# A change to a kernel

A Trainium2 kernel in raw Bass. Each change is traced through the code before it is run; then its result is given, and at the end why.

## The inputs

From the reference program:

~~~python
D_MODEL = 1024
BATCH = 1
SEQ = 1024
DEPTH = 1
DEC_BATCH = 1
DEC_SEQ = 64
PAST_LEN = 512
CHUNK = 64
HEAD_DIM = 64
A_HEADS = 8
A_KV = 2
IDX_HEADS = 4
IDX_DIM = 64
TOPK_MAX = 256
Q_BLOCK = 128
B_HEADS = 8
B_KV = 2
WINDOW = 128
W_CHUNKS = WINDOW // CHUNK
A_WIDTH = A_HEADS * HEAD_DIM
B_WIDTH = B_HEADS * HEAD_DIM
N_BUCKETS = 32
MAX_DISTANCE = 1024
EPS = 1e-6
NEG = -1e30
COL_NAMES = ('a_q', 'a_k', 'a_v', 'a_z', 'i_q', 'i_k', 'i_w', 'b_q', 'b_k', 'b_v', 'b_z', 'g_a', 'g_b')
COL_SIZES = (A_WIDTH, A_KV * HEAD_DIM, A_KV * HEAD_DIM, A_WIDTH, IDX_HEADS * IDX_DIM, IDX_DIM, IDX_HEADS,
             B_WIDTH, B_KV * HEAD_DIM, B_KV * HEAD_DIM, B_WIDTH, D_MODEL, D_MODEL)
IN_WIDTH = sum(COL_SIZES)
kernel_name = 'hybrid_dsa_swa_stream_step'
_drawn_inputs = setup_inputs
def setup_inputs(seed: int = 0) -> dict:
    key = jax.random.key(seed)
    ks = jax.random.split(key, 22)
    f32 = jnp.float32
    def nrm(k, shape, s=1.0):
        return s * jax.random.normal(k, shape, f32)
    wc = min(WINDOW, PAST_LEN)
    return {
        'x_prompt': nrm(ks[0], (BATCH, SEQ, D_MODEL)),
        'x_sample': nrm(ks[1], (DEC_BATCH, DEC_SEQ, D_MODEL)),
        'cache_a_k': nrm(ks[2], (DEPTH, DEC_BATCH, PAST_LEN, A_KV, HEAD_DIM)),
        'cache_a_v': nrm(ks[3], (DEPTH, DEC_BATCH, PAST_LEN, A_KV, HEAD_DIM)),
        'cache_a_ik': nrm(ks[4], (DEPTH, DEC_BATCH, PAST_LEN, IDX_DIM)),
        'cache_b_k': nrm(ks[5], (DEPTH, DEC_BATCH, wc, B_KV, HEAD_DIM)),
        'cache_b_v': nrm(ks[6], (DEPTH, DEC_BATCH, wc, B_KV, HEAD_DIM)),
        'c_prompt': nrm(ks[7], (BATCH, D_MODEL)),
        'c_sample': nrm(ks[8], (DEC_BATCH, D_MODEL)),
        'norm_g': 1.0 + nrm(ks[9], (DEPTH, D_MODEL), 0.05),
        'w_ada': nrm(ks[10], (DEPTH, D_MODEL, 3 * D_MODEL), 0.5 * D_MODEL ** -0.5),
        'b_ada': nrm(ks[11], (DEPTH, 3 * D_MODEL), 0.01),
        'w_in': nrm(ks[12], (DEPTH, D_MODEL, IN_WIDTH), D_MODEL ** -0.5),
        'a_q_norm': 1.0 + nrm(ks[13], (DEPTH, HEAD_DIM), 0.05),
        'a_k_norm': 1.0 + nrm(ks[14], (DEPTH, HEAD_DIM), 0.05),
        'b_q_norm': 1.0 + nrm(ks[15], (DEPTH, HEAD_DIM), 0.05),
        'b_k_norm': 1.0 + nrm(ks[16], (DEPTH, HEAD_DIM), 0.05),
        'b_sinks': nrm(ks[17], (DEPTH, B_HEADS)),
        'rel_bias': nrm(ks[18], (N_BUCKETS, A_HEADS + B_HEADS), 0.5),
        'w_oa': nrm(ks[19], (DEPTH, A_WIDTH, D_MODEL), A_WIDTH ** -0.5),
        'w_ob': nrm(ks[20], (DEPTH, B_WIDTH, D_MODEL), B_WIDTH ** -0.5),
        'w_out': nrm(ks[21], (DEPTH, D_MODEL, D_MODEL), D_MODEL ** -0.5),
    }
def setup_inputs(seed=0):
    import zlib
    import numpy as np
    out = dict(_drawn_inputs(seed))
    spreads = {}
    factors = {'cache_a_k': 5.068,
     'cache_a_v': 3.998,
     'cache_a_ik': 4.492,
     'b_ada': 4.099,
     'a_q_norm': 8.0,
     'b_q_norm': 43.38,
     'b_sinks': 64.0,
     'rel_bias': 6.302}
    for name, (base, spread) in spreads.items():
        noise = np.random.default_rng([zlib.crc32(name.encode()), seed]).standard_normal(out[name].shape)
        drawn = base * np.exp(spread * noise) if base else spread * noise
        out[name] = jnp.asarray(drawn.astype(out[name].dtype))
    for name, factor in factors.items():
        out[name] = (out[name] * factor).astype(out[name].dtype)
    return out
~~~

## The kernel

This version passes the check below. Parts that the changes do not touch are left out, as marked.

~~~python
import concourse.bass as bass
from concourse import mybir
from contextlib import ExitStack
F32 = mybir.dt.float32
F32R = mybir.dt.float32r
BF16 = mybir.dt.bfloat16
I32 = mybir.dt.int32
ALU = mybir.AluOpType
ACT = mybir.ActivationFunctionType
AX = mybir.AxisListType
D = 1024
KD = D // 128
SEQ, DEC, PAST, WIN = 1024, 64, 512, 128
TOK = SEQ + DEC
NT = SEQ // 128 + 1
SAMPLE = NT - 1
HD = 64
CHUNK = 64
IDX_W = 4 * HD + HD + 4
NAT_W = 1536
CW = 512
GROUPS = [(0, 384), (384, 384), (768, 320)]
# ... lines 23 to 28 left out
def rows_of(t):
    return DEC if t == SAMPLE else 128
# ... lines 31 to 34 left out
def build_program(nc, t):
    ctx = ExitStack()
    with ctx:
        def at(name, shape, dt, offset):
            return nc.alloc_sbuf_tensor_at(name, shape, dt, offset=SBUF0 + offset)
        def sem(name):
            return ctx.enter_context(nc.semaphore(name))
        PS = ctx.enter_context(nc.psum_tensor("PS", [128, 8, 512], F32))
        def bank(b):
            return PS[:, b, :]
        HH = at("HH", [128, KD, TOK], F32R, 0)
        HL = at("HL", [128, KD, TOK], F32R, 34816)
        WB = 69632
# ... lines 48 to 50 left out
        XB = WB + 65536 + 8192
        XT = at("XT", [128, KD, TOK], F32, XB)
        IQT = at("IQT", [128, 4, TOK], F32R, XB)
        IKT = at("IKT", [128, 2, SEQ], F32R, XB + 17408)
        IKTS = at("IKTS", [128, 2, PAST + DEC], F32R, XB + 25600)
        STG2 = at("STG2", [128, 2, CW], F32, XB + 30208)
        STG = at("STG", [128, 3, CW], F32, XB)
# ... lines 58 to 60 left out
        SCB = XB + 34816
# ... lines 62 to 71 left out
        MROW = at("MROW", [2, 2 * D], F32, 61440)
        MROWG = at("MROWG", [2, D], F32, WB + 32768 + 24576)
        off = [SM]
        def small(name, shape, dt=F32):
            n = 1
            for s in shape[1:]:
                n *= s
            n *= 2 if dt == BF16 else 4
            h = at(name, shape, dt, off[0])
            off[0] += (n + 31) // 32 * 32
            return h
        IDF = small("IDF", [128, 128])
# ... lines 84 to 99 left out
        RT = small("RT", [128, NT])
        RY = small("RY", [128, NT])
        IW = small("IW", [128, NT, 4])
        GROW = small("GROW", [16, 128])
        M8 = small("M8", [128, 2, 8])
        NM = small("NM", [128, 2, 8])
# ... lines 106 to 112 stand in the diff
        SSQ = at("SSQ", [128, NT * 20], F32, off[0] + 9792)
        RVQ = at("RVQ", [128, NT * 20], F32, off[0])
        RIQ = at("RIQ", [128, NT * 20], I32, off[0] + 768)
        RTQ = at("RTQ", [128, NT * 20], F32, off[0] + 1536)
        RYQ = at("RYQ", [128, NT * 20], F32, XB + 23552)
# ... lines 118 to 120 left out
        KTA = at("KTA", [128, 2, 2, SEQ], F32R, 40960)
        KTAS = at("KTAS", [128, 2, 2, PAST + DEC], F32R, 57344)
        QKV = at("QKV", [128, 2, NAT_W], F32, WB)
        QS = at("QS", [128, 16, 2, HD], F32R, WB + 12288)
        KS = at("KS", [128, 4, 4, HD], F32R, WB + 20480)
        QT = [at("QT0", [128, 16, 128], F32R, WB + 24576), at("QT1", [128, 16, 128], F32R, WB + 65536)]
        BT0 = at("BT0", [128, 8, 128], F32, WB + 65536)
        VA0 = at("VA0", [128, 128], F32, SCB + 18432)
        KTB = at("KTB", [128, 2, 2, SEQ], F32R, 102400)
        KTBS = at("KTBS", [128, 2, 2, WIN + DEC], F32R, 118784)
        VA = at("VA", [128, 8, 128], F32, 121856)
# ... lines 132 to 144 stand in the diff
        ZH = at("ZH", [128, KD, TOK], F32R, 0)
        ZL = at("ZL", [128, KD, TOK], F32R, 34816)
        MH = at("MH", [128, KD, TOK], F32R, 69632)
        ML = at("ML", [128, KD, TOK], F32R, 104448)
        ZST = [at(f"ZST{g}", [128, KD, GROUPS[g][1]], F32, (WB, WB + 12288, 122880)[g]) for g in range(3)]
        WOH = [at("WOH0", [128, KD, 128], F32R, 135168), at("WOH1", [128, KD, 128], F32R, XB)]
        WOL = [at("WOL0", [128, KD, 128], F32R, 139264), at("WOL1", [128, KD, 128], F32R, XB + 4096)]
        ORAW = at("ORAW", [128, 2, KD, 128], F32, XB + 8192)
        GT = at("GT", [128, 3, 2, 384], F32, XB + 16384)
        TM = at("TM", [128, 2, 3, 384], F32, XB + 25600)
# ... lines 155 to 161 left out
        UQ = [at("UQ0", [128, 2, YW], F32, SCB + 16384), at("UQ1", [128, 2, YW], F32, off[0] + 8192)]
        URAW = [at(f"URAW{i}", [128, KD, YW], F32, XB + 8192 * i) for i in range(2)]
        XR = at("XR", [128, 3, YW], F32, 57344)
        YT = at("YT", [128, 3, YW], F32, 57344 + 3072)
        YO = at("YO", [128, 3, YW], F32, 57344 + 6144)
# ... lines 167 to 172 stand in the diff
        gated = nc.dram_tensor("gated", [2 * KD, 128], F32).ap()
        consts_in = sem("consts_in")
# ... lines 175 to 225 left out
        zt_in = sem("zt_in")
# ... lines 227 to 231 left out
        qs_lo = sem("qs_lo")
# ... lines 233 to 239 left out
        tr_pe = sem("tr_pe")
        tev_dve = sem("tev_dve")
        tev_act = sem("tev_act")
# ... lines 243 to 248 stand in the diff
        uq_in = [sem(f"uq_in{i}") for i in range(2)]
        az_hi = sem("az_hi")
# ... lines 251 to 254 left out
        g_in = [sem(f"g_in{i}") for i in range(3)]
# ... lines 256 to 270 left out
        for tt in range(2, NT):
# ... lines 272 to 275 left out
        for tt in range(NT):
# ... lines 277 to 279 left out
        def tcols(tt):
            return slice(128 * tt, 128 * tt + rows_of(tt))
# ... lines 282 to 296 left out
        STG_Q = [p - NT for p in range(NP)]
# ... lines 298 to 302 left out
            return (1, 1, 1, 1, 1, 0, 1, 0, 1)[p] if p < NT else (p - 7) % 4
        ITEMS = NT + PAST // 128
# ... lines 305 to 311 stand in the diff
            tt, br, _ = UNITS[u]
            return keys_b(tt) if br else keys_of(tt)
        S0, S1 = -23, NU + 9
        TP = {s: [] for s in range(S0, S1)}
        for s in range(S0, S1):
            if 0 <= s - 2 < NU:
                for j in range((unit_keys(s - 2) + 511) // 512):
                    TP[s].append(("P", s - 2, j))
        for tt in range(NT):
            base = 16 * (tt - 1)
            for j in range(4):
                TP[base + 9 + j].append(("Q", tt, j))
            for j in range(2):
# ... lines 325 to 332 stand in the diff
        assert all(TQ[n][1] == ("Q", 0, n) for n in range(EARLY_T))
        PREP0 = {16 * (tt - 1): tt for tt in range(NT)}
        CACHE_STEP = {16 * (2 + i): i for i in range(5)}
        LOAD_AT, NORM_AT, SPLIT_AT = -7, -5, 2
        def prep(s, after):
            return PREP0.get(s - after)
        def k_stores(tt):
# ... lines 340 to 348 stand in the diff
        def evacs(q):
            return EV[:q + 1].count("V"), EV[:q + 1].count("S")
        def wait_evacs(eng, q):
            v, a = evacs(q)
            if v:
                eng.wait_ge(tev_dve, v)
            if a:
                eng.wait_ge(tev_act, a)
        def wait_evac(eng, q):
            eng.wait_ge(tev_dve if EV[q] == "V" else tev_act, evacs(q)[EV[q] == "S"])
        def last_t(u):
            return TIDX[("P", u, (unit_keys(u) + 511) // 512 - 1)]
        def t_evac(eng, copy, x, done):
            q = TIDX[x]
            eng.wait_ge(tr_pe, q + 1)
            src = bank(4 + q % 2).rearrange("p (b n) -> p b n", b=4)
            if x[0] == "P":
# ... lines 366 to 374 stand in the diff
                    last = copy(dst[0:part, full, 0:r], src[0:part, full, 0:r])
            elif x[0] == "Q":
                if x[1] == 1:
                    eng.wait_ge(min_done, 8)
                if x[1] >= 2:
# ... lines 380 to 391 stand in the diff
                elif x[1] == SAMPLE:
                    dst = KTBS[:, :, :, WIN:WIN + DEC] if x[2] else KTAS[:, :, :, PAST:PAST + DEC]
                else:
                    dst = (KTB if x[2] else KTA)[:, :, :, tcols(x[1])]
                r = rows_of(x[1]) if x[0] == "K" else 128
                last = copy(dst, bank(4 + q % 2).rearrange("p (a b n) -> p a b n", a=2, b=2)[:, :, :, 0:r])
# ... lines 398 to 412 left out
        def _(sp):
# ... lines 414 to 421 left out
            def wada_load(k):
                sp.dma_start(WADA[k][:], t["w_ada"][128 * k:128 * (k + 1), :]).then_inc(wada_in[k], 16)
            def xn_load(tt):
                src = t["x_sample"] if tt == SAMPLE else t["x_prompt"][tcols(tt), :]
                sp.dma_start(XNAT[tt][0:rows_of(tt), :], src).then_inc(x_in[tt], 16)
            sp.dma_start(CS[:], t["c_cols"]).then_inc(c_in, 16)
            wada_load(0)
            for dst, src in ((IDF[:], t["ident"]), (NG[:], t["ng_cols"]),
                             (BADA[:], t["bada_cols"]), (RELB[:], t["rel_bias"]), (ONEH[:], t["onehot"]),
                             (GAM[:], t["gammas"]), (SINK[:], t["sinks"])):
                sp.dma_start(dst, src).then_inc(consts_in, 16)
# ... lines 433 to 447 left out
            for i in range(ITEMS):
                if i < NT:
                    r = rows_of(i)
                    sp.wait_ge(idx_evac, i + 1)
                    dst = t["sa_ik"] if i == SAMPLE else t["pa_ik"][tcols(i), :]
# ... lines 453 to 462 left out
            for p, (c, j, w) in enumerate(PIECES):
# ... lines 464 to 475 left out
                else:
                    b = 4 * (c - 4) + w[1]
                    g0, gn = GROUPS[w[2]]
# ... lines 479 to 481 left out
                if c == 3:
# ... lines 483 to 487 left out
                    elif j == 4:
                        sp.dma_start(btbd.rearrange("p h j -> h p j"), bass.AP(bvd.tensor, 8 * BIAS_L + 895, [[BIAS_L, 8], [-1, 128], [1, 256]])).then_inc(bias_out, 16)
                if c == NCH - 1 and j == 0:
# ... lines 491 to 495 left out
                    for tt in range(2):
                        sp.dma_start(QKV[:, tt, :], snat[tcols(tt), :]).then_inc(qkv_in[tt], 16)
                    for dst, src in ((t["pa_v"], snat[0:SEQ, 640:768]), (t["sa_v"], snat[SEQ:TOK, 640:768]),
# ... lines 499 to 502 left out
                        sp.dma_start(dst, src).then_inc(copy_out, 16)
                if c == NCH - 1 and j == 9:
# ... lines 505 to 508 left out
                    sp.dma_start(VA0[:], snat[0:128, 640:768]).then_inc(kva_in, 16)
                if c == NCH - 1 and j == 8:
                    sp.wait_ge(xn4_ready, 1)
                    sp.dma_start(t["pa_k"][tcols(0), :], XNB[:, 8:10, :]).then_inc(k_out, 16)
# ... lines 513 to 515 left out
            sp.dma_start(VB[:], vp[:, :, 1408:1536]).then_inc(kvb_in, 16)
            sp.dma_start(BTA[:, :, 768:1024], btad[:, :, 768:1024]).then_inc(kvc_in, 16)
            sp.dma_start(VA[:], vp[:, :, 640:768]).then_inc(kvc_in, 16)
            for dst, src in ((CK[:, 0:4, :], t["cache_ak"].rearrange("(n p) c -> p n c", p=128)), (CK[:, 4, :], t["cache_bk"]),
# ... lines 520 to 522 left out
                sp.dma_start(dst, src).then_inc(rest_in, 16)
# ... lines 524 to 534 left out
            def z_load(g):
                for i in range(2):
                    sp.wait_ge(att_out[i], 16 * min(3 * (g + 1), NT))
                g0, gn = GROUPS[g]
                sp.dma_start(ZST[g][:], att_v[:, :, g0:g0 + gn]).then_inc(z_in[g], 16)
            def g_load(i):
                j, g = OPROJ[i]
                g0, gn = GROUPS[g]
                for b in range(2):
                    sp.dma_start(GT[:, i % 3, b, 0:gn], gz[D * (1 + b) + 128 * j:D * (1 + b) + 128 * (j + 1), g0:g0 + gn]).then_inc(g_in[i % 3], 16)
            def early_loads():
                sp.wait_ge(qs_lo, NT)
                sp.wait_ge(tr_pe, TIDX[("K", SAMPLE, 1)] + 1)
                sp.wait_ge(k_out, 16 * k_stores(SAMPLE))
                sp.wait_ge(xn4_ready, NT)
                z_load(0)
# ... lines 551 to 553 left out
            for s in range(S0, S1):
                if s == NU - 14:
                    early_loads()
                if s == NU + 1:
                    sp.wait_ge(exp_done, NU)
                    g_load(0)
                if s == 10:
                    sp.dma_start(BTA[:, :, 0:768], btad[:, :, 0:768]).then_inc(bta_in, 16)
                tt = prep(s, LOAD_AT)
# ... lines 563 to 574 stand in the diff
                    if tt >= 1:
                        sp.wait_ge(xn4_ready, tt + 1)
                        dst = t["sa_k"] if tt == SAMPLE else t["pa_k"][tcols(tt), :]
                        sp.dma_start(dst, XNB[0:r, 8:10, :]).then_inc(k_out, 16)
                    if tt == SAMPLE:
# ... lines 580 to 592 stand in the diff
                if i >= 3:
                    sp.wait_ge(m_dve, i - 2)
                if i >= 1:
                    g_load(i)
                if i == 6:
                    for b in range(2):
                        sp.dma_start(GATE[:, b, :], bass.AP(gated.tensor, 128 * b, [[0, 128], [256, KD], [1, 128]])).then_inc(gate_in, 16)
# ... lines 600 to 611 left out
            def x_load(i):
# ... lines 613 to 617 left out
                src = t["x_sample"] if tt == SAMPLE else t["x_prompt"][tcols(tt), :]
                sp.dma_start(XR[0:rows_of(tt), i % 3, :], src[:, YW * c:YW * (c + 1)]).then_inc(xr_in[i % 3], 16)
# ... lines 620 to 623 left out
            for i in range(NYC * NT):
# ... lines 625 to 629 left out
                dst = t["y_sample"] if tt == SAMPLE else t["y_prompt"][tcols(tt), :]
                sp.dma_start(dst[:, YW * c:YW * (c + 1)], YO[0:rows_of(tt), i % 3, :]).then_inc(y_out[i % 3], 16)
# ... lines 632 to 636 left out
            sp.wait_ge(k_out, 16 * k_stores(SAMPLE))
# ... lines 638 to 642 left out
        def _(pool):
# ... lines 644 to 674 left out
            for p, (c, j, w) in enumerate(PIECES):
                if c == 1:
                    continue
                if w[0] == "z":
                    z = ZP.index(p)
                    q = STG_Q[p]
                    gn = GROUPS[w[2]][1]
                    pool.wait_ge(piece_ev, p + 1)
                    pool.wait_ge(stg_out[q % 3], 16 * (q // 3))
                    nc.gpsimd.tensor_tensor(STG[:, q % 3, 0:gn], ZS[:, z % 2, 0:gn], ZC[:, z % 2, 0:gn], ALU.mult).then_inc(z_pool, 1)
# ... lines 685 to 688 left out
            for s in range(S0, S1):
                tt = prep(s, NORM_AT)
                if tt is not None:
# ... lines 692 to 703 left out
                    nc.gpsimd.tensor_tensor(XNB[0:r, :, :], XG[0:r, :, :],
                                            RYQ[0:r, 20 * tt:20 * tt + 20].unsqueeze(2).broadcast_to([r, 20, HD]), ALU.mult).then_inc(xn4_ready, 1)
                tt = prep(s, SPLIT_AT)
                if tt is not None:
                    r = rows_of(tt)
                    pool.wait_ge(qs_hi, tt + 1)
                    for br in range(2):
                        nc.gpsimd.tensor_tensor(QS[0:r, 8 * br:8 * br + 8, 1, :], XNB[0:r, 10 * br:10 * br + 8, :],
                                                QS[0:r, 8 * br:8 * br + 8, 0, :].bitcast(F32), ALU.subtract)
                    for b in range(2):
                        for br in range(2):
# ... lines 715 to 720 stand in the diff
                    for b in range(2):
                        last = nc.gpsimd.tensor_tensor(KSC[:, :, 2 + b, :], CK[:, i, :].rearrange("p (h d) -> p h d", h=2),
# ... lines 723 to 727 left out
            for i in range(3 * KD):
                j, g = OPROJ[i]
                g0, gn = GROUPS[g]
                pool.wait_ge(m_hi, i + 1)
                nc.gpsimd.tensor_tensor(ML[:, j, g0:g0 + gn], TM[:, i % 2, 2, 0:gn], MH[:, j, g0:g0 + gn].bitcast(F32), ALU.subtract).then_inc(m_lo, 1)
# ... lines 733 to 751 left out
        def _(act):
# ... lines 753 to 765 left out
            for q in range(2 * NT):
                tt, half = q // 2, q % 2
                r = rows_of(tt)
                act.wait_ge(xt_pe, q + 1)
                nc.scalar.activation(XT[:, 4 * half:4 * half + 4, tcols(tt)],
                                     bank(q % 2).rearrange("p (k n) -> p k n", k=4)[:, :, 0:r], ACT.Copy).then_inc(xt_evac, 1)
# ... lines 772 to 797 left out
            def nat_evac(c, j, p):
                r = rows_of(j)
                dst = STG2[0:r, p % 2, :] if c == 1 else STG[0:r, STG_Q[p] % 3, :]
# ... lines 801 to 811 left out
            for i in range(ITEMS + 1):
# ... lines 813 to 825 left out
                if i >= 1:
# ... lines 827 to 833 left out
                    if j < SAMPLE:
                        dst = IKT[:, :, tcols(j)]
                    elif j == SAMPLE:
                        dst = IKTS[:, :, PAST:PAST + DEC]
                    else:
                        dst = IKTS[:, :, 128 * (j - NT):128 * (j - NT + 1)]
# ... lines 840 to 854 left out
            for p, (c, j, w) in enumerate(PIECES):
# ... lines 856 to 863 left out
                else:
                    gn = GROUPS[w[2]][1]
                    if w[0] == "g":
                        nc.scalar.activation(STG[:, q % 3, 0:gn], bank(pbank(p))[:, 0:gn], ACT.Sigmoid).then_inc(piece_ev, 1)
                    else:
# ... lines 869 to 872 left out
                        nc.scalar.activation(ZC[:, z % 2, 0:gn], bank(pbank(p))[:, 0:gn], ACT.Copy).then_inc(piece_ev, 1)
# ... lines 874 to 879 left out
            def attention_high(g, half):
                g0, gn = GROUPS[g]
                act.wait_ge(z_in[g], 16)
                ks = slice(4 * half, 4 * half + 4)
                nc.scalar.activation(ZH[:, ks, g0:g0 + gn], ZST[g][:, ks, :], ACT.Copy).then_inc(az_hi, 1)
            for s in range(S0, S1):
# ... lines 886 to 893 left out
                if 0 <= s < NU:
                    u = s
                    tt, br, h = UNITS[u]
                    r, nk = rows_of(tt), unit_keys(u)
                    act.wait_ge(min_done, u + 1)
                    if u >= 3:
                        act.wait_ge(tr_pe, last_t(u - 3) + 1)
                    nc.scalar.activation(PB[u % 3][0:r, 0:nk], LG[u % 2][0:r, 0:nk], ACT.Exp, scale=-1.0,
                                         bias=NM[0:r, br, h:h + 1], accum_out=DEN[0:r, br, h:h + 1]).then_inc(exp_done, 1)
                if s == NU - 3:
                    act.wait_ge(oraw_in[0], 16)
                    act.wait_ge(qk_pe, NU - 16)
                    nc.scalar.activation(WOH[0][:], ORAW[:, 0, :, :], ACT.Copy).then_inc(ow_hi, 1)
                if s in (NU - 1, NU + 1):
                    act.wait_ge(min_done, NU - 8)
# ... lines 909 to 916 left out
                if s in CACHE_STEP:
                    i = CACHE_STEP[s]
                    if i >= 1:
                        act.wait_ge(tr_pe, TIDX[("C", i - 1, 0)] + 1)
                    for d in range(2):
# ... lines 922 to 928 stand in the diff
            nc.scalar.activation(WOH[1][:], ORAW[:, 1, :, :], ACT.Copy).then_inc(ow_hi, 1)
            for i in range(3 * KD):
                j, g = OPROJ[i]
                g0, gn = GROUPS[g]
                act.wait_ge(m_dve, i + 1)
                nc.scalar.activation(MH[:, j, g0:g0 + gn], TM[:, i % 2, 2, 0:gn], ACT.Copy).then_inc(m_hi, 1)
# ... lines 935 to 950 left out
        def _(dve):
            V = nc.vector
            steps = [0]
            def link(ins):
                steps[0] += 1
                ins.then_inc(dve_step, 1)
                dve.wait_ge(dve_step, steps[0])
            dve.wait_ge(c_sig, 1)
            V.tensor_tensor(CSIL[:], CS[:], CG[:], ALU.mult).then_inc(c_ready, 1)
            dve.wait_ge(consts_in, 16 * N_SMALL)
            V.tensor_copy(IDR[:], IDF[:])
            V.tensor_copy(IDB[:], IDF[:]).then_inc(ident_ready, 1)
# ... lines 963 to 965 left out
            for i in range(3):
                n = min(512, BIAS_L - 512 * i)
                dve.wait_ge(bias_pe, i + 1)
                V.tensor_scalar(BV[:, 512 * i:512 * i + n], bank(i % 2)[0:16, 0:n], -1.0, None, ALU.mult).then_inc(bias_sb, 1)
            for a, b in ((0, 4), (4, NT)):
# ... lines 971 to 976 left out
                for tt in range(a, b):
                    r = rows_of(tt)
                    V.tensor_scalar(XNAT[tt][0:r, :], XNAT[tt][0:r, :], RY[0:r, tt:tt + 1], None, ALU.mult).then_inc(xn_ready, 1)
            dve.wait_ge(ada_done, 1)
            V.tensor_copy(MROW[:, 0:D], PS[0:2, 2:4, :].rearrange("p b n -> p (b n)")).then_inc(mrow_ready, 1)
# ... lines 982 to 1078 left out
            V.tensor_scalar(ry, ry, -HD ** -0.5, None, ALU.mult).then_inc(rms_ready, 1)
            pick_rounds((SAMPLE,), KSEL_S // 8, 3)
            def attention_low(q):
                g, ks = q // 2, slice(4 * (q % 2), 4 * (q % 2) + 4)
                g0, gn = GROUPS[g]
                dve.wait_ge(az_hi, q + 1)
                V.tensor_tensor(ZL[:, ks, g0:g0 + gn], ZST[g][:, ks, :], ZH[:, ks, g0:g0 + gn].bitcast(F32), ALU.subtract).then_inc(az_lo, 1)
            for s in range(S0, S1):
                if s == NU + 2:
                    dve.wait_ge(qk_pe, NU)
# ... lines 1089 to 1104 left out
                if 0 <= s < NU:
                    u = s
                    tt, br, h = UNITS[u]
# ... lines 1108 to 1118 left out
                    V.tensor_tensor_reduce(out=LG[u % 2][0:r, 0:nk], in0=v, in1=bias, scale=1.0, scalar=init,
                                           op0=ALU.add, op1=ALU.min, accum_out=NM[0:r, br, h:h + 1]).then_inc(min_done, 1)
# ... lines 1121 to 1125 left out
                        dve.wait_ge(sink_act, g)
                    V.tensor_tensor(SD[0:r, :], NM[0:r, 1, :], SINK[0:r, :], ALU.add).then_inc(sink_sum, 1)
# ... lines 1128 to 1148 stand in the diff
                j, g = OPROJ[i]
                gn = GROUPS[g][1]
                dve.wait_ge(o_pe, i + 1)
                dve.wait_ge(g_in[i % 3], 32 * (i // 3 + 1))
                if i >= 2:
                    dve.wait_ge(m_lo, i - 1)
                V.tensor_tensor(TM[:, i % 2, 0, 0:gn], bank(2 * (i % 2))[:, 0:gn], GT[:, i % 3, 0, 0:gn], ALU.mult)
                link(V.tensor_tensor(TM[:, i % 2, 1, 0:gn], bank(2 * (i % 2) + 1)[:, 0:gn], GT[:, i % 3, 1, 0:gn], ALU.mult))
                V.tensor_tensor(TM[:, i % 2, 2, 0:gn], TM[:, i % 2, 0, 0:gn], TM[:, i % 2, 1, 0:gn], ALU.add).then_inc(m_dve, 1)
                if i == 1:
                    for q in range(4, 6):
                        attention_low(q)
            dve.wait_ge(gate_in, 32)
            for i in range(NYC * NT):
# ... lines 1163 to 1167 left out
                V.tensor_tensor(YT[0:r, i % 3, :], bank(4 + i % 3)[0:r, 0:YW],
                                GATE[0:r, int(tt == SAMPLE), YW * c:YW * (c + 1)], ALU.mult).then_inc(y_mul, 1)
        @block.tensor
        def _(pe):
            T = nc.tensor
# ... lines 1173 to 1182 left out
            def bias_rows(i):
# ... lines 1184 to 1186 left out
                T.matmul(bank(i % 2)[0:16, 0:n], RELB[:], ONEH[:, 512 * i:512 * i + n], start=True, stop=True).then_inc(bias_pe, 1)
# ... lines 1188 to 1218 left out
            for c in range(24):
# ... lines 1220 to 1225 left out
                src = MROW[:, 128 * c:128 * (c + 1)] if c < 16 else MROWG[:, 128 * (c - 16):128 * (c - 15)]
# ... lines 1227 to 1240 left out
            def piece(p, quarters=range(4)):
# ... lines 1242 to 1254 left out
                for k in range(2 * quarters[0], 2 * quarters[-1] + 2):
# ... lines 1256 to 1258 left out
                    else:
                        g0, gn = GROUPS[w[2]]
# ... lines 1261 to 1285 left out
            T.transpose(bank(7)[0:16, 0:128], MOD[:, 16:24, :].rearrange("p k j -> p (k j)"), IDF[:]).then_inc(gate_pe, 1)
            pe.wait_ge(lo_done, KD)
            pe.wait_ge(ident_ready, 1)
            for i in range(ITEMS + 1):
# ... lines 1290 to 1295 left out
                if i >= 1:
# ... lines 1297 to 1302 left out
                    for h in range(6):
                        if h < 4 and j >= NT:
                            continue
                        dst = bank(2)[:, 128 * h:128 * h + r] if h < 4 else bank(3)[:, 128 * (h - 4):128 * (h - 4) + r]
# ... lines 1307 to 1317 left out
            def transposes(x):
# ... lines 1319 to 1322 left out
                if x[0] == "P":
                    u = x[1]
                    tt = UNITS[u][0]
                    r, nk = rows_of(tt), unit_keys(u)
                    pe.wait_ge(exp_done, u + 1)
# ... lines 1328 to 1338 stand in the diff
                        pe.wait_ge(cache_lo, x[1] + 1)
                        src = [KSC[:, kv, 2 * p:2 * p + 2, :] for kv in range(2) for p in range(2)]
                    else:
                        r = rows_of(x[1])
                        pe.wait_ge(qs_lo, x[1] + 1)
                        if x[0] == "Q":
                            src = [QS[0:r, 4 * x[2] + b, :, :] for b in range(4)]
                        else:
                            src = [KS[0:r, 2 * x[2] + kv, 2 * p:2 * p + 2, :] for kv in range(2) for p in range(2)]
                    for b in range(4):
                        last = T.transpose(out[:, 128 * b:128 * b + r].bitcast(F32R), src[b].rearrange("p a d -> p (a d)"), IDR[0:r, 0:r])
                last.then_inc(tr_pe, 1)
# ... lines 1351 to 1356 left out
            for s in range(S0, S1):
# ... lines 1358 to 1365 left out
                if 0 <= s < NU:
                    u = s
                    tt, br, h = UNITS[u]
                    r, nk = rows_of(tt), unit_keys(u)
                    if h == 0:
                        wait_evacs(pe, TIDX[("K", tt, 1)])
# ... lines 1372 to 1377 left out
                    for b in range(0, nk, 512):
                        m = min(512, nk - b)
                        out = PS[0:r, 2 * (u % 2) + b // 512, 0:m]
                        for part in range(2):
                            last = T.matmul(out, QT[tt % 2][:, 8 * br + h, 0:r], keys[:, h // 4, part, k0 + b:k0 + b + m],
                                            start=(part == 0), stop=(part == 1 and br == 1))
                        if br == 0:
                            last = T.matmul(out, IDB[0:r, 0:r], MASK[0:r, MOFF[tt] + b:MOFF[tt] + b + m], start=False, stop=True)
                    last.then_inc(qk_pe, 1)
# ... lines 1387 to 1410 stand in the diff
                g0, gn = GROUPS[g]
                if g == 0:
# ... lines 1413 to 1441 left out
def kernel(**inputs):
    import numpy as np
    import concourse.bacc as bacc
    from concourse.bass_utils import run_bass_kernel_spmd
    f = np.float32
# ... lines 1447 to 1452 stand in the diff
    n = np.abs(rel)
    large = 8 + (np.log(np.maximum(n, 1).astype(f) / f(8)) / f(np.log(128.0)) * f(8)).astype(np.int32)
    bucket = (rel > 0) * 16 + np.where(n < 8, n, np.minimum(large, 15))
# ... lines 1456 to 1463 stand in the diff
        "c_cols": np.ascontiguousarray(np.stack([cols(x["c_prompt"]), cols(x["c_sample"])], axis=2)),
        "ng_cols": cols(x["norm_g"]), "bada_cols": cols(x["b_ada"]),
        "gammas": np.ascontiguousarray(np.broadcast_to(
            np.stack([x[k][0] for k in ("a_q_norm", "a_k_norm", "b_q_norm", "b_k_norm")])[None], (128, 4, HD))),
        "sinks": np.ascontiguousarray(np.broadcast_to(x["b_sinks"], (128, 8))),
# ... lines 1469 to 1481 left out
~~~

## The check

Each version is built for the chip and then run in the instruction-level simulator with its race detector on. The run must end, and the outputs must be finite and agree with the reference within bounds. A version can fail by a data race, a semaphore race, a deadlock, NaN or inf, wrong values, a read of memory that it has not written, or a refusal by the build. The simulator fills memory that was never written with NaN and refuses most reads of bytes that still belong to an earlier tile.

## Change 1, to the kernel above

~~~diff
--- before.py
+++ after.py
@@ -106,7 +106,7 @@
         DEN = small("DEN", [128, 2, 8])
         ES = small("ES", [128, 2, 8])
         SD = small("SD", [128, 8])
-        RDEN = small("RDEN", [128, 8])
+        RDEN = small("RDEN", [128, 2, 8])
         IN2 = [at(f"IN{i}", [128, 6, 2, HD], F32R, off[0] + 3072 * i) for i in range(2)]
         NIDX = at("NIDX", [128, 2, IDX_W], F32, off[0] + 6144)
         CIK = at("CIK", [128, 4, HD], F32, off[0] + 6144 + 2624)
@@ -132,13 +132,14 @@
         VAS = at("VAS", [128, 5, 128], F32, 125952)
         VB = at("VB", [128, 8, 128], F32, 128512)
         VBS = at("VBS", [128, 2, 128], F32, 132608)
-        XNB = at("XNB", [128, 20, HD], F32, XB + 6144)
-        XG = at("XG", [128, 20, HD], F32, XB + 12288)
-        LG = [at("LG0", [128, 1024], F32, XB), at("LG1", [128, 1024], F32, XB + 17408)]
-        ATTN = [at("ATTN0", [128, 512], F32, XB + 4096), at("ATTN1", [128, 512], F32, 67584)]
+        XNB = at("XNB", [128, 20, HD], F32, XB + 8192)
+        XG = at("XG", [128, 20, HD], F32, XB + 13312)
+        LG = [at("LG0", [128, 1024], F32, XB), at("LG1", [128, 1024], F32, XB + 4096)]
         PB = [at("PB0", [128, 1024], F32, SCB), at("PB1", [128, 1024], F32, SCB + 4096), at("PB2", [128, 1024], F32, off[0] + 4096)]
-        ZT = at("ZT", [128, 4, 128], F32, XB + 21504)
-        PT = at("PT", [128, 2, 1024], F32, SCB + 8192)
+        ZT = at("ZT", [128, 4, 128], F32, 67584)
+        RB = at("RB", [128, 4, 128], F32, WB + 16384)
+        PT = [at("PT0", [128, 1024], F32, SCB + 8192), at("PT1", [128, 1024], F32, SCB + 12288),
+              at("PT2", [128, 1024], F32, XB + 18432)]
         KSC = at("KSC", [128, 2, 4, HD], F32R, SCB + 16384)
         ATS = at("ATS", [128, 2, 4, 128], F32, off[0])
         CK = at("CK", [128, 5, 128], F32, off[0] + 8192)
@@ -167,6 +168,7 @@
         snat = nc.dram_tensor("snat", [TOK, NAT_W], F32).ap()
         gz = nc.dram_tensor("gz", [3 * D, TOK], F32).ap()
         attd = nc.dram_tensor("attd", [D, TOK], F32).ap()
+        rdd = nc.dram_tensor("rdd", [2 * NT, 8, 128], F32).ap()
         btad = nc.dram_tensor("btad", [128, 8, 1024], F32).ap()
         btbd = nc.dram_tensor("btbd", [128, 8, 256], F32).ap()
         bvd = nc.dram_tensor("bvd", [16, BIAS_L], F32).ap()
@@ -243,6 +245,10 @@
         pv_pe = sem("pv_pe")
         sink_sum = sem("sink_sum")
         sink_act = sem("sink_act")
+        rden_done = sem("rden_done")
+        rdd_out = sem("rdd_out")
+        rb_in = sem("rb_in")
+        zr_done = sem("zr_done")
         att_done = sem("att_done")
         att_out = [sem(f"att_out{i}") for i in range(2)]
         z_in = [sem(f"z_in{i}") for i in range(3)]
@@ -305,7 +311,8 @@
         EARLY_ROUNDS = 8
         SCORED = [tt for tt in range(2, NT)]
         SHEADS = [(tt, h) for tt in SCORED for h in range(4)]
-        UNITS = [(tt, br, h) for tt in range(NT) for br in range(2) for h in range(8)]
+        HEADS = [4 * (i % 2) + i // 2 for i in range(8)]
+        UNITS = [(tt, br, h) for tt in range(NT) for br in range(2) for h in HEADS]
         NU = len(UNITS)
         OPROJ = [(0, 0), (0, 1), (1, 0), (1, 1), (0, 2), (1, 2)] + [(j, g) for j in range(2, KD) for g in range(3)]
         def unit_keys(u):
@@ -325,8 +332,6 @@
                 TP[base + 13 + j].append(("K", tt, j))
         for i in range(5):
             TP[16 * (2 + i) + 6].append(("C", i, 0))
-        for g in range(2 * NT):
-            TP[8 * g + 15].append(("A", g // 2, g % 2))
         TQ = [(s, x) for s in range(S0, S1) for x in TP[s]]
         TIDX = {x: q for q, (_, x) in enumerate(TQ)}
         EARLY_T = 4
@@ -340,9 +345,7 @@
             return tt + 1 + (tt >= SAMPLE - 1) + (tt >= SAMPLE)
         EV = []
         for q, (_, x) in enumerate(TQ):
-            if x[0] == "A":
-                EV.append("V")
-            elif x[0] == "P" and unit_keys(x[1]) > 512:
+            if x[0] == "P" and unit_keys(x[1]) > 512:
                 EV.append("SV"[x[2]])
             else:
                 EV.append("V" if EV.count("V") <= EV.count("S") else "S")
@@ -366,9 +369,9 @@
                 u, j = x[1], x[2]
                 r, nk = rows_of(UNITS[u][0]), unit_keys(u) - 512 * j
                 full, part = min(4, nk // 128), nk % 128 if nk < 512 else 0
-                dst = PT[:, u % 2, 512 * j:512 * (j + 1)].rearrange("p (b n) -> p b n", b=4)
-                if u >= 2:
-                    eng.wait_ge(pv_pe, u - 1)
+                dst = PT[u % 3][:, 512 * j:512 * (j + 1)].rearrange("p (b n) -> p b n", b=4)
+                if u >= 3:
+                    eng.wait_ge(pv_pe, (u - 3) // 2 + 1)
                 if full:
                     last = copy(dst[:, 0:full, 0:r], src[:, 0:full, 0:r])
                 if part:
@@ -380,12 +383,6 @@
                     eng.wait_ge(qk_pe, 16 * (x[1] - 1))
                 r = rows_of(x[1])
                 last = copy(QT[x[1] % 2][:, 4 * x[2]:4 * x[2] + 4, 0:r], src[:, :, 0:r])
-            elif x[0] == "A":
-                g, r = 2 * x[1] + x[2], rows_of(x[1])
-                if g >= 2:
-                    eng.wait_ge(att_out[g % 2], 16 * (g // 2))
-                eng.wait_ge(zt_in, 16 * (g + 1))
-                last = nc.vector.tensor_tensor(ATS[:, g % 2, :, 0:r], src[:, :, 0:r], ZT[:, :, 0:r], ALU.mult)
             else:
                 if x[0] == "C":
                     dst = KTAS[:, :, :, 128 * x[1]:128 * (x[1] + 1)] if x[1] < 4 else KTBS[:, :, :, 0:WIN]
@@ -563,12 +560,22 @@
                 if tt is not None and tt >= 2:
                     sp.wait_ge(xg_ready, tt - 1)
                     sp.dma_start(QKV[0:rows_of(tt), tt % 2, :], snat[tcols(tt), :]).then_inc(qkv_in[tt % 2], 16)
-                if s % 8 == 0 and 8 <= s < NU + 8:
+                if s % 8 == 1 and 9 <= s < NU + 8:
                     g = s // 8 - 1
+                    r = rows_of(g // 2)
                     if g >= 1:
-                        wait_evac(sp, TIDX[("A", (g - 1) // 2, (g - 1) % 2)])
-                    sp.dma_start(ZT[:, :, 0:rows_of(g // 2)],
+                        sp.wait_ge(att_done, g)
+                    sp.dma_start(ZT[:, :, 0:r],
                                  gz[512 * (g % 2):512 * (g % 2) + 512, tcols(g // 2)].rearrange("(b p) n -> p b n", p=128)).then_inc(zt_in, 16)
+                    sp.wait_ge(rden_done, g + 1)
+                    sp.dma_start(rdd[g, :, 0:r].rearrange("h q -> q h"), RDEN[0:r, g % 2, :], allow_slow_non_contiguous=True).then_inc(rdd_out, 16)
+                if s % 8 == 2 and 10 <= s < NU + 8:
+                    g = s // 8 - 1
+                    r = rows_of(g // 2)
+                    sp.wait_ge(rdd_out, 16 * (g + 1))
+                    for kv in range(2):
+                        sp.dma_start(RB[HD * kv:HD * (kv + 1), :, 0:r],
+                                     bass.AP(rdd.tensor, 1024 * g + 512 * kv, [[0, HD], [128, 4], [1, r]])).then_inc(rb_in, 16)
                 tt = prep(s, SPLIT_AT)
                 if tt is not None:
                     r = rows_of(tt)
@@ -580,13 +587,12 @@
                         sp.dma_start(t["sb_k"][WIN - DEC:WIN, :], XNB[0:r, 18:20, :]).then_inc(k_out, 16)
                     if tt == SAMPLE - 1:
                         sp.dma_start(t["pb_k"], XNB[0:r, 18:20, :]).then_inc(k_out, 16)
-                for x in TP.get(s - 1, []):
-                    if x[0] == "A":
-                        tt, br = x[1], x[2]
-                        g = 2 * tt + br
-                        wait_evac(sp, TIDX[x])
-                        sp.dma_start(attd[512 * br:512 * (br + 1), tcols(tt)].rearrange("(b p) n -> p b n", p=128),
-                                     ATS[:, g % 2, :, 0:rows_of(tt)]).then_inc(att_out[g % 2], 16)
+                if s % 8 == 6 and 14 <= s < NU + 8:
+                    g = s // 8 - 1
+                    tt, br = g // 2, g % 2
+                    sp.wait_ge(att_done, g + 1)
+                    sp.dma_start(attd[512 * br:512 * (br + 1), tcols(tt)].rearrange("(b p) n -> p b n", p=128),
+                                 ATS[:, g % 2, :, 0:rows_of(tt)]).then_inc(att_out[g % 2], 16)
             z_load(2)
             for i in range(3 * KD):
                 j, g = OPROJ[i]
@@ -715,6 +721,12 @@
                             last = nc.gpsimd.tensor_tensor(KS[0:r, 2 * br:2 * br + 2, 2 + b, :], XNB[0:r, 10 * br + 8:10 * br + 10, :],
                                                            KS[0:r, 2 * br:2 * br + 2, 0, :].bitcast(F32), ALU.subtract)
                     last.then_inc(qs_lo, 1)
+                if s % 8 == 3 and 11 <= s < NU + 8:
+                    g = s // 8 - 1
+                    r = rows_of(g // 2)
+                    pool.wait_ge(zt_in, 16 * (g + 1))
+                    pool.wait_ge(rb_in, 32 * (g + 1))
+                    nc.gpsimd.tensor_tensor(ZT[:, :, 0:r], ZT[:, :, 0:r], RB[:, :, 0:r], ALU.mult).then_inc(zr_done, 1)
                 if s in CACHE_STEP:
                     i = CACHE_STEP[s]
                     pool.wait_ge(cache_hi, i + 1)
@@ -922,7 +934,7 @@
                         last = nc.scalar.activation(KSC[:, :, d, :], CK[:, i, :].rearrange("p (h d) -> p h d", h=2), ACT.Copy)
                     last.then_inc(cache_hi, 1)
             act.wait_ge(min_done, NU)
-            act.wait_ge(pv_pe, NU)
+            act.wait_ge(pv_pe, NU // 2)
             for half in range(2):
                 attention_high(1, half)
             act.wait_ge(oraw_in[1], 16)
@@ -1128,21 +1140,26 @@
                 for x in TP[s]:
                     if EV[TIDX[x]] == "V":
                         t_evac(dve, V.tensor_copy, x, tev_dve)
-                if (s - 11) % 8 == 0 and 11 <= s <= NU + 3:
-                    g = (s - 11) // 8
+                if s % 8 == 1 and 9 <= s <= NU + 1:
+                    g = s // 8 - 1
                     tt, br = g // 2, g % 2
                     r = rows_of(tt)
                     dve.wait_ge(exp_done, 8 * (g + 1))
                     if br:
                         dve.wait_ge(sink_act, tt + 1)
                         link(V.tensor_tensor(DEN[0:r, 1, :], DEN[0:r, 1, :], ES[0:r, 0, :], ALU.add))
-                    link(V.reciprocal(RDEN[0:r, :], DEN[0:r, br, :]))
-                    dve.wait_ge(pv_pe, 8 * (g + 1))
                     if g >= 2:
-                        dve.wait_ge(tr_pe, TIDX[("A", (g - 2) // 2, br)] + 1)
-                    V.tensor_tensor(ATTN[br][0:r, :].rearrange("p (h d) -> p h d", h=8),
-                                    bank(6 + br)[0:r, :].rearrange("p (h d) -> p h d", h=8),
-                                    RDEN[0:r, :].unsqueeze(2).broadcast_to([r, 8, HD]), ALU.mult).then_inc(att_done, 1)
+                        dve.wait_ge(rdd_out, 16 * (g - 1))
+                    V.reciprocal(RDEN[0:r, br, :], DEN[0:r, br, :]).then_inc(rden_done, 1)
+                if s % 8 == 4 and 12 <= s <= NU + 4:
+                    g = s // 8 - 1
+                    r = rows_of(g // 2)
+                    dve.wait_ge(pv_pe, 4 * (g + 1))
+                    dve.wait_ge(zr_done, g + 1)
+                    if g >= 2:
+                        dve.wait_ge(att_out[g % 2], 16 * (g // 2))
+                    V.tensor_tensor(ATS[:, g % 2, :, 0:r], bank(6 + g % 2).rearrange("p (b n) -> p b n", b=4)[:, :, 0:r],
+                                    ZT[:, :, 0:r], ALU.mult).then_inc(att_done, 1)
             for q in range(2, 4):
                 attention_low(q)
             for i in range(3 * KD):
@@ -1328,11 +1345,6 @@
                     for b in range(4 * x[2], min(4 * x[2] + 4, (nk + 127) // 128)):
                         m = min(128, nk - 128 * b)
                         last = T.transpose(out[0:m, 128 * (b % 4):128 * (b % 4) + r], PB[u % 3][0:r, 128 * b:128 * b + m], IDF[0:r, 0:r])
-                elif x[0] == "A":
-                    g, r = 2 * x[1] + x[2], rows_of(x[1])
-                    pe.wait_ge(att_done, g + 1)
-                    for b in range(4):
-                        last = T.transpose(out[:, 128 * b:128 * b + r], ATTN[x[2]][0:r, 128 * b:128 * (b + 1)], IDF[0:r, 0:r])
                 else:
                     if x[0] == "C":
                         r = 128
@@ -1387,24 +1399,25 @@
                 for x in TP[s]:
                     if TIDX[x] >= EARLY_T:
                         transposes(x)
-                if 0 <= s - 3 < NU:
-                    u = s - 3
+                if 0 <= s - 3 < NU and s % 2 == 0:
+                    u = s - 4
                     tt, br, h = UNITS[u]
                     r, nk = rows_of(tt), unit_keys(u)
-                    wait_evacs(pe, last_t(u))
+                    wait_evacs(pe, last_t(u + 1))
                     g = 2 * tt + br
                     if h == 0 and g >= 2:
                         pe.wait_ge(att_done, g - 1)
                     kb = (nk + 127) // 128
-                    kv = slice(HD * (h // 4), HD * (h // 4) + HD)
                     for b in range(kb):
                         m = min(128, nk - 128 * b)
-                        if br == 0:
-                            v = VAS[0:m, b, kv] if tt == SAMPLE else VA[0:m, b, kv] if tt else VA0[:, kv]
-                        else:
-                            v = VBS[0:m, b, kv] if tt == SAMPLE else VB[0:m, max(tt - 1, 0) + b, kv]
-                        last = T.matmul(bank(6 + br)[0:r, HD * h:HD * (h + 1)], PT[0:m, u % 2, 128 * b:128 * b + r], v,
-                                        start=(b == 0), stop=(b == kb - 1))
+                        for kv in range(2):
+                            half = slice(HD * kv, HD * (kv + 1))
+                            if br == 0:
+                                v = VAS[0:m, b, half] if tt == SAMPLE else VA[0:m, b, half] if tt else VA0[:, half]
+                            else:
+                                v = VBS[0:m, b, half] if tt == SAMPLE else VB[0:m, max(tt - 1, 0) + b, half]
+                            last = T.matmul(PS[half, 6 + br, 128 * h:128 * h + r], v, PT[(u + kv) % 3][0:m, 128 * b:128 * b + r],
+                                            start=(b == 0), stop=(b == kb - 1))
                     last.then_inc(pv_pe, 1)
             for i in range(3 * KD):
                 j, g = OPROJ[i]
@@ -1447,6 +1460,10 @@
     x = {n: np.ascontiguousarray(a) for n, a in inputs.items()}
     w_in = x["w_in"][0]
     spans = ((1280, 1604), (0, 768), (1604, 2372), (768, 1280), (2372, 2884), (2884, 4932))
+    pair = np.arange(512).reshape(2, 4, HD).transpose(1, 0, 2).reshape(-1)
+    w_all = np.concatenate([w_in[:, a:b] for a, b in spans], axis=1)
+    zc = IDX_W + NAT_W
+    w_all[:, zc:zc + D] = w_all[:, zc + np.concatenate([pair, 512 + pair])]
     def cols(v):
         return np.ascontiguousarray(v.reshape(-1, 128).T)
     rel = np.arange(BIAS_L) - (SEQ - 1)
@@ -1456,8 +1473,8 @@
     onehot = (np.arange(32)[:, None] == bucket[None, :]).astype(f)
     arrays = {
         "x_prompt": x["x_prompt"][0], "x_sample": x["x_sample"][0],
-        "w_all": np.concatenate([w_in[:, a:b] for a, b in spans], axis=1),
-        "w_ada": x["w_ada"][0], "w_o": np.concatenate([x["w_oa"][0], x["w_ob"][0]], axis=0), "w_out": x["w_out"][0],
+        "w_all": w_all,
+        "w_ada": x["w_ada"][0], "w_o": np.concatenate([x["w_oa"][0][pair], x["w_ob"][0][pair]], axis=0), "w_out": x["w_out"][0],
         "cache_ak": x["cache_a_k"].reshape(PAST, 128), "cache_av": x["cache_a_v"].reshape(PAST, 128),
         "cache_ik": x["cache_a_ik"].reshape(PAST, HD),
         "cache_bk": x["cache_b_k"].reshape(WIN, 128), "cache_bv": x["cache_b_v"].reshape(WIN, 128),
~~~

### Trace

1. Hunks in order.
- RDEN becomes [128,2,8], 32 bytes larger; every `off[0]`-based tensor shifts by 32.
- XNB to XB+8192, XG to XB+13312, LG1 to XB+4096, ATTN removed, ZT to 67584, new RB at WB+16384, PT becomes three buffers, PT2 at XB+18432.
- New DRAM `rdd`; new semaphores rden_done, rdd_out, rb_in, zr_done.
- UNITS head order becomes 0,4,1,5,2,6,3,7.
- "A" transposes removed from TP, EV, t_evac, PE.
- P evacuation writes PT[u%3], waits pv_pe (u-3)//2+1.
- SP: ZT load at s%8==1, RDEN store to rdd, RB load at s%8==2, attd store at s%8==6.
- Pool: ZT*=RB at s%8==3.
- ACT: pv_pe NU//2.
- DVE: reciprocal at s%8==1, ATS product from bank 6+g%2 at s%8==4.
- PE: paired PV matmuls into partition halves of bank 6+br.
- Host: permutes z columns and w_o rows.

2. Addresses. WB=69632, XB=69632+65536+8192=143360, SCB=XB+34816. LG0 XB..+4096, LG1 +4096..8192, XNB +8192..13312 (20·64·4=5120), XG +13312..18432, PT2 +18432..22528, RYQ from +23552. No overlap among these. ZT takes 67584..69632; KTAS ends at 57344+4·576·4=66560, clear. RB takes WB+16384..WB+18432 (4·128·4=2048 bytes).

3. Does RB lie in free space? QS is `[128, 16, 2, HD]` F32R at WB+12288: 16·2·64·4=8192 bytes, so WB+12288..WB+20480, which agrees with KS starting at WB+20480. Each QS row is 512 bytes, so RB covers QS rows 8 to 11 exactly, the br=1 query heads 0 to 3 (`QS[0:r, 8 * br:8 * br + 8, 1, :]`). QS stays live through the attention loop.

4. When is QS in use? PREP0 maps 16(tt-1) to tt and SPLIT_AT=2, so Pool writes the low half of tile tt at step 16(tt-1)+2 after `qs_hi >= tt+1`. The high-half writer is in lines left out. PE reads `QS[0:r, 4 * x[2] + b]` for ("Q",tt,j) at step 16(tt-1)+9+j; j=2 reads rows 8 to 11 at step 16(tt-1)+11. Tile 1: written at step 2, read at 11. Tile 2: written at 18, read at 27.

5. When is RB written? SP at s=10,18,26,... with g=s//8-1. The waits in front of the g=0 load are `rdd_out >= 16`, behind it `rden_done >= 1`, behind that `exp_done >= 8`, which is ACT step 7. Do these imply that ("Q",1,2) has finished on PE? exp of unit 7 waits `tr_pe` for last_t(4), the P transpose at step 6, and min_done 8, the QK of step 7. Nothing reaches PE step 11. Earlier SP waits (xn4_ready, xg_ready) do not reach it either. In the other direction, ("Q",1,2) waits only `qs_lo >= 2` in the printed lines; the few lines at the head of `transposes` are left out, lie in no hunk, and the only wait for the new `rb_in` stands in the Pool hunk. So the DMA write of RB for g=0 and the PE read of QS rows 8 to 11 touch the same bytes unordered.

6. The conflict repeats. g=1: RB load at SP step 18 waits rdd_out 32, from rden_done 2 at DVE step 17; Pool writes QS low rows 8..15 for tile 2 at its step 18, gated on qs_hi 3 only, then at step 19 waits rb_in 64 and reads RB. No semaphore joins the RB DMA and that Pool write. g=2: load at 26 against ("Q",2,2) at 27, as in step 5. Whichever lands later destroys the other's data: reciprocals in the query rows or query values in RB. For g=0 Pool's step-2 write precedes DVE only if a chain exists; even granting it, the PE read stays open.

7. RB against its own reader. Load g waits (via the step before on SP) `att_done >= g`, which follows zr_done g, the Pool read of RB for g-1. Closed by `sp.wait_ge(att_done, g)`. The same wait covers the ZT reload against the DVE read and Pool write. rb_in gets two 16s per g and Pool waits 32(g+1), the full count; loads of g+1 cannot issue before att_done g+1, so no early fill. zt_in and rdd_out have one DMA in flight each for the same reason.

8. RDEN and rdd. Reciprocal for g overwrites slot g%2 after `rdd_out >= 16*(g-1)`, the store of g-2. Closed. rdd[g] is [8,128] head by query; offset 1024g+512kv selects heads 4kv..4kv+3, broadcast over 64 partitions; the Trainium skill, "DMA: Bandwidth & Descriptors", allows a repeating source. For the sample tile only columns 0:64 are written and read. DEN[br] is read at DVE step 8g+9 and next written by exp of unit 8g+16, which waits min_done 8g+17, a later DVE instruction.

9. PT ring. pv_pe rises once per pair: s=4 gives u=0, count 1; s=6 u=2, count 2; last s=NU+2, u=NU-2, count 72=NU//2. Evacuation of u=3 into PT0 needs pair (0,1): (0)//2+1=1. u=4 into PT1: 1//2+1=1. u=5 into PT2 needs pair (2,3): 2. Correct. Deadlock? At s=4 PE waits for evacs of unit 1 (step 3), no pv wait. At step 5 the evac of unit 3 needs count 1, given at step 4. At step 7 unit 5 needs count 2, from step 6. No cycle. DVE at s=8g+12 needs 4(g+1): pair u=8g+6 runs at step 8g+10. PE's `att_done >= g-1` at step 8g+4 needs DVE step 8g-4. SP step 8g+9 needs att_done g from DVE step 8g+4. All point backwards.

10. PSUM flags. kv=0 writes partitions 0..63, kv=1 64..127 of bank 6+br, interleaved with start at b==0. The Trainium skill, "PSUM — Partial Sum Buffer", states that first_mm clears bits only on the quadrants written and that different column tiles may share a bank on disjoint partitions. A later head's start clears bits of finished heads only. Output columns 128h..128h+r with h in 0..3 for even u fit the bank. Partition p of block b holds head b+4(p//64), matching `pair` and RB.

11. PT2 reuses bytes once held by XG and ZT in the old layout and by IKT earlier; its first write is the evacuation of unit 2, and the lines ordering the index phase before it are left out. The last group g=17 stores at s=150<152 and att_out totals stay 9 per branch, matching z_load.

12. Weighing. Counts, PSUM groups and host permutation are consistent, and no deadlock appears. The fault is RB placed on live QS rows 8 to 11: the first RB load at step 10 is unordered with the PE read at step 11, on every schedule, and corrupted values would only follow later. A refusal to read bytes last written under another name is the near alternative. The expected first failure is the data race.

Verdict before the run: it fails with a data race (chance of passing: 2 in 100).

### Result

The version failed with a data race.

~~~text
RaceCondition: Single-core race (core 0)
WRITE(RB_149) without proper synchronization with prior op READ(QS_129) which is PE instruction #2981, but this WRITE is only synchronized with PE instructions through #2968. The current op is SDMA packets on HWDGE queue of SP (qSPDynamicHW) engines 0,1,2,3,4,5,6,7,8,9,10,11,12,13,14,15 (#247 on engine 0).
Prior Instruction I-8871 :  PE Matmult wait:S[qs_lo]>=2 out=[dt.float32r@PS_set+2048:[[4096, 128], [1, 128]]] in=[dt.float32r@IDR_89_set:[[128, 128], [1, 128]], dt.float32r@QS_129_set+1024:[[2048, 128], [1, 128]]] start_tensor_calc=True stop_tensor_calc=True is_transpose=True tile_size=(128, 128) tile_position=(0, 0) 
Current Instruction I-641 :  SP DMACopy wait:S[rdd_out]>=16 out=[dt.float32@RB_149_set:[[512, 64], [1, 512]]] in=[dt.float32@rdd_set:[[0, 64], [1, 512]]] queue=qSPDynamicHW mode=Copy oob_is_err=True cce_op=AluOpType.bypass single_packet=False ant_dge_precooked=False  update:S[rb_in]+=16
~~~

## Trying a fix

Steps 3 and 5 found this fault. The message's `WRITE(RB_149)` on the SP queue, released by `rdd_out` 16, meets PE #2981 reading QS at +1024, row 8, for ("Q",1,2); the write is synchronized only through PE #2968. A repair needs bytes dead at every load: `ATS[:, g % 2]` before its own product. Separately, PT2 (XB+18432 to XB+22528) overlaps GT slot 0, loaded at step NU+1.

~~~diff
--- before.py
+++ after.py
@@ -138,7 +138,6 @@
         PB = [at("PB0", [128, 1024], F32, SCB), at("PB1", [128, 1024], F32, SCB + 4096), at("PB2", [128, 1024], F32, off[0] + 4096)]
         ZT = at("ZT", [128, 4, 128], F32, 67584)
-        RB = at("RB", [128, 4, 128], F32, WB + 16384)
         PT = [at("PT0", [128, 1024], F32, SCB + 8192), at("PT1", [128, 1024], F32, SCB + 12288),
-              at("PT2", [128, 1024], F32, XB + 18432)]
+              at("PT2", [128, 1024], F32, XB + 19456)]
         KSC = at("KSC", [128, 2, 4, HD], F32R, SCB + 16384)
         ATS = at("ATS", [128, 2, 4, 128], F32, off[0])
@@ -574,6 +573,8 @@
                     r = rows_of(g // 2)
                     sp.wait_ge(rdd_out, 16 * (g + 1))
+                    if g >= 2:
+                        sp.wait_ge(att_out[g % 2], 16 * (g // 2))
                     for kv in range(2):
-                        sp.dma_start(RB[HD * kv:HD * (kv + 1), :, 0:r],
+                        sp.dma_start(ATS[HD * kv:HD * (kv + 1), g % 2, :, 0:r],
                                      bass.AP(rdd.tensor, 1024 * g + 512 * kv, [[0, HD], [128, 4], [1, r]])).then_inc(rb_in, 16)
                 tt = prep(s, SPLIT_AT)
@@ -727,5 +728,5 @@
                     pool.wait_ge(zt_in, 16 * (g + 1))
                     pool.wait_ge(rb_in, 32 * (g + 1))
-                    nc.gpsimd.tensor_tensor(ZT[:, :, 0:r], ZT[:, :, 0:r], RB[:, :, 0:r], ALU.mult).then_inc(zr_done, 1)
+                    nc.gpsimd.tensor_tensor(ZT[:, :, 0:r], ZT[:, :, 0:r], ATS[:, g % 2, :, 0:r], ALU.mult).then_inc(zr_done, 1)
                 if s in CACHE_STEP:
                     i = CACHE_STEP[s]
~~~

The reciprocals leave QS. Load g waits for the store of g-2 from its ATS slot; Pool reads it before `zr_done`, and only then does the DVE product overwrite it. The store lies many steps back, so no cycle forms. PT2 now fills XB+19456 to XB+23552, between GT slot 0 and RYQ. The risks are left-out tensors at `off[0]`, now written from step 10, and late faults the first one hid; neither seems likely. Chance of passing: 80 in 100.

The patched version failed with a data race.

~~~text
RaceCondition: Single-core race (core 0)
WRITE(ZL_156) without proper synchronization with prior op READ(ZT_148) which is DVE instruction #1107, but this WRITE is only synchronized with DVE instructions through #1104.
Prior Instruction I-5334 : DVE TensorTensor wait:S[att_out1]>=128 out=[dt.float32@ATS_153_set+512:[[1024, 128], [128, 4], [1, 64]]] in=[dt.float32@PS_set+3584:[[4096, 128], [128, 4], [1, 64]], dt.float32@ZT_148_set:[[512, 128], [128, 4], [1, 64]]] op=AluOpType.mult  update:S[att_done]++1
Current Instruction I-5338 : DVE TensorTensor wait:S[az_hi]>=4 out=[dt.float32r@ZL_156_set+4736:[[8704, 128], [1088, 4], [1, 384]]] in=[dt.float32@ZST1_160_set+1536:[[3072, 128], [1, 1536]], dt.float32@ZH_155_set+4736:[[8704, 128], [1088, 4], [1, 384]]] op=AluOpType.subtract  update:S[az_lo]++1
~~~

### A second try, on top of the first

The QS race is gone; the run reached the end of attention, and another fault that it hid now shows. The message's write is `attention_low(3)`: `az_hi` 4, ZL from element 4*1088+384. For k=7 and g=1 it covers bytes 34816+4*(7*1088+384) = 66816 to 68352. Change 1 moved ZT to 67584, so 768 bytes coincide. The prior operation, DVE #1107, is the sample tile's product, which reads ZT and raises `att_done`; the write is synchronized with DVE only through #1104. ATTN1 lay there before, so the ZT line set this off. Program order on DVE is not accepted as completion. DVE must wait for `att_done` 2*NT before the low halves of group 1. Group 0 ends at 66816, below ZT; groups 1 and 2 follow the wait.

~~~diff
--- before.py
+++ after.py
@@ -1162,4 +1162,5 @@
                     V.tensor_tensor(ATS[:, g % 2, :, 0:r], bank(6 + g % 2).rearrange("p (b n) -> p b n", b=4)[:, :, 0:r],
                                     ZT[:, :, 0:r], ALU.mult).then_inc(att_done, 1)
+            dve.wait_ge(att_done, 2 * NT)
             for q in range(2, 4):
                 attention_low(q)
~~~

The 18 products raise `att_done` to exactly 18, all earlier in DVE order, so the wait ends and no later increment can disturb it. It covers the last ZT read; the Pool write of ZT is already behind `zr_done`. PT2 and GT slot 1 meet only after every `att_out`, and LG1 lies under WOL1, likely written after `ow_hi` 2. The left-out output-phase lines keep some risk of a further hidden overlap. Chance of passing: 86 in 100.

The patched version passed the check.

The run confirms that nothing else in the kernel fails the check; nothing was run on a chip. The patch cures both faults and keeps the change. It orders slightly more than the fault needs: `attention_low(2)`, whose rows k=0 to 3 end below ZT, also waits for the last product. The move of PT2 was never tested alone. The printed lines call for it: `g_load(0)` waits for `exp_done` NU, while PE reads PT2 for unit NU-1 only at step NU+2, and no printed wait joins the two. The remarks on `off[0]` tensors and WOL1 were guesses at left-out lines.

## Why change 1 failed

The rule comes from the message and from the Trainium skill, "Trainium Architecture — The Big Picture": engines are ordered only by semaphores, and unsynchronised access to the same memory is a real hazard. The QS reads also stand in the kernel before the change, but RB, the destination of the racing DMA, did not exist there.

The second fault follows the checker's rule as its message shows it: a compute instruction's write over bytes that an earlier compute instruction of the same engine read needs that read's completion, by a wait or an explicit drain, and not program order alone. Before the change ATTN1 lay at 67584, and its printed readers were transposes on PE; DVE did not read it.

A chip would be harmed by the first fault: a load that lands before the transpose replaces four query heads with reciprocals (not run).

The trace in hindsight. Steps 3 and 5 decided it and named the reported pair. The message settles the doubt of step 5 about the left-out head of `transposes`, and the alternative of step 12.

Step 2 compared ZT with KTAS alone and missed ZL, which the first try's run then reported.

Step 3 overstates in "QS stays live through the attention loop": its last reads are the sample tile's ("Q",8,j) transposes, at PE steps 121 to 124, and the loop runs to step 152. The loads that steps 5 and 6 name lie well before that, so the verdict is untouched.

Step 11 is false in "held by XG and ZT in the old layout": old XG ended at XB+17408; PT2 (XB+18432 to XB+22528) covers parts of old LG1 and old ZT. It also missed that GT slot 0 (XB+16384 to XB+19456) overlaps PT2, with `g_load(0)` behind `exp_done` NU; no run reported that overlap.

The Pool write against RB in step 6 has the same cause as the reported race (not run); the patched version does not have it. Steps 4, 5 and 11 flagged left-out lines.

To carry over. When a change places a new SBUF tensor, or moves an old one, at a hand-written offset, compute its byte range against every tensor still live in that phase and every tensor written in the next. For each overlap, look for what orders every write of either tensor against the reads and writes of the other, in both directions, also where both stand on one engine.
